# A change to a kernel

A Trainium2 kernel in raw Bass. Each change is traced through the code before it is run; then its result is given, and at the end why.

## The inputs

From the reference program:

~~~python
D_MODEL = 1024
BATCH = 1
SEQ = 256
DEPTH = 2
HEAD_DIM = 64
N_HEADS_A = 4
N_HEADS_B = 4
N_HEADS_C = 4
N_HEADS_D = 4
N_KV_D = 2
DIFF_DIM = HEAD_DIM // 2
IDX_HEADS = 8
IDX_DIM = 64
TOPK_MAX = 256
WINDOW = 128
BLOCK = 128
D_FF = 4 * D_MODEL
D_PLE = 256
ROPE_THETA = 10000.0
EPS = 1e-6
NEG_INF = -1e30
MIX_WIDTH = (N_HEADS_A + N_HEADS_B + N_HEADS_C + N_HEADS_D) * HEAD_DIM
SPLIT_WIDTHS = (
    N_HEADS_A * HEAD_DIM, N_HEADS_A * HEAD_DIM, N_HEADS_A * HEAD_DIM,
    IDX_HEADS * IDX_DIM, IDX_DIM, IDX_HEADS,
    N_HEADS_B * HEAD_DIM, N_HEADS_B * HEAD_DIM, N_HEADS_B * HEAD_DIM,
    N_HEADS_B,
    N_HEADS_C * HEAD_DIM, N_HEADS_C * HEAD_DIM, N_HEADS_C * HEAD_DIM,
    N_HEADS_D * HEAD_DIM, N_KV_D * HEAD_DIM, N_KV_D * HEAD_DIM,
)
D_IN = sum(SPLIT_WIDTHS)
D_MIX = D_MODEL
A_DIM = D_MIX // 4
A_GROUPS = 4
A_CHUNK = 128
B_HEAD_DIM = 128
B_DIM = D_MIX // 2
B_HEADS = B_DIM // B_HEAD_DIM
B_CONV = 4
B_CHUNK = 64
C_HEAD_DIM = 64
C_QBLOCK = 128
def setup_inputs(seed=0):
    out = dict(first_inputs(seed))
    for name, value in second_inputs(seed + 1).items():
        if name != "x":
            out[name + "_2"] = value
    return out
def setup_inputs(seed=0):
    import zlib
    import numpy as np
    out = dict(_drawn_inputs(seed))
    spreads = {}
    factors = {'lambda_q2': 3.304,
     'a_ln_g_2': 25.028,
     'a_ln_b_2': 28.665,
     'a_bs_2': 7.547,
     'b_norm_g_2': 14.982}
    for name, (base, spread) in spreads.items():
        noise = np.random.default_rng([zlib.crc32(name.encode()), seed]).standard_normal(out[name].shape)
        drawn = base * np.exp(spread * noise) if base else spread * noise
        out[name] = __import__('jax').numpy.asarray(drawn.astype(out[name].dtype))
    for name, factor in factors.items():
        out[name] = (out[name] * factor).astype(out[name].dtype)
    return out
~~~

## The kernel

This version passes the check below. Parts that the changes do not touch are left out, as marked.

~~~python
import math
from contextlib import ExitStack
import numpy as np
import concourse.bass as bass
from concourse import mybir
F32 = mybir.dt.float32
F32R = mybir.dt.float32r
I32 = mybir.dt.int32
U32 = mybir.dt.uint32
ALU = mybir.AluOpType
ACT = mybir.ActivationFunctionType
AX_X = mybir.AxisListType.X
P = 128
D = 1024
S = 256
NTB = S // P
# ... lines 17 to 25 left out
A_Q, A_K, A_V, A_IQ, A_IK, A_IW = 0, 256, 512, 768, 1280, 1344
B_Q, B_K, B_V, B_F = 1352, 1608, 1864, 2120
C_Q, C_K, C_V = 2124, 2380, 2636
D_Q, D_K, D_V, D_IN = 2892, 3148, 3276, 3404
# ... lines 30 to 43 left out
H = 3
# ... lines 45 to 70 left out
    for tb in range(NTB):
# ... lines 72 to 95 left out
        self.sem, self.made, self.seen = sem, 0, {}
    def next(self, who, n=1):
        self.seen[who] = self.seen.get(who, 0) + n
        return self.seen[who]
def build(nc, at, n_const, const_d, w, out_d):
    ctx = ExitStack()
    def sb(name, shape, dt=F32):
        return ctx.enter_context(nc.sbuf_tensor(name, shape, dt))
    def sig(name):
        return Signal(ctx.enter_context(nc.semaphore(name)))
# ... lines 106 to 114 left out
    XN = sb("XN", [P, NTB, D])
# ... lines 116 to 131 left out
    G = ctx.enter_context(nc.psum_tensor("G", [P, 4, 512], F32))
    T = [ctx.enter_context(nc.psum_tensor(f"T{i}", [P, 512], F32)) for i in range(2)]
    Sp = ctx.enter_context(nc.psum_tensor("Sp", [P, 2, 512], F32))
    def c(name):
        o, n = at[name]
        return C[:, o:o + n]
# ... lines 138 to 160 left out
    iws, cums = small(16).rearrange("p (t h) -> p t h", t=2), small(8).rearrange("p (t h) -> p t h", t=2)
# ... lines 162 to 168 left out
    PROJ = ar(0, NTB * D_IN).rearrange("p (t n) -> p t n", t=NTB)
    o = NTB * D_IN
    QKT = ar(o, 21 * S).rearrange("p (b s) -> p b s", b=21)
# ... lines 172 to 176 left out
    PT = ar(o, 1024).rearrange("p (k m t) -> p k m t", k=2, m=4)
    o += 1024
    NMB = ar(o, 1536)
    NMB0 = ar(o, 512).rearrange("p (h s) -> p h s", h=4)
    NMB1 = ar(o + 512, 1024).rearrange("p (h s) -> p h s", h=4)
# ... lines 182 to 189 left out
    LF = sb("LF", [P, NTB, 4])
    GL = sb("GL", [P, NTB, 4])
    BETA = sb("BETA", [P, NTB, 4])
    ROT = sb("ROT", [P, 384])
    RCOS = ROT[:, 0:128].rearrange("p (t n) -> p t n", t=2)
    RSIN = ROT[:, 128:256].rearrange("p (t n) -> p t n", t=2)
    RCOS32 = ROT[:, 256:320].rearrange("p (t n) -> p t n", t=2)
    RSIN32 = ROT[:, 320:384].rearrange("p (t n) -> p t n", t=2)
# ... lines 198 to 278 left out
    g_dve, g_act = sig("g_taken_dve"), sig("g_taken_act")
# ... lines 280 to 285 left out
    dstep, astep, pstep = sig("dve_step"), sig("act_step"), sig("pool_step")
    a2d, d2a = sig("act_to_dve"), sig("dve_to_act")
    d2p, p2d = sig("dve_to_pool"), sig("pool_to_dve")
    d2pe = sig("dve_to_pe")
    a2pe = sig("act_to_pe")
    pe2d, pe2a = sig("pe_to_dve"), sig("pe_to_act")
    p2pe = sig("pool_to_pe")
    scores, taken = sig("scores_ready"), sig("scores_taken")
    maxed, probs, comb = sig("max_ready"), sig("probs_ready"), sig("diff_ready")
    pv_done, o_ready = sig("pv_ready"), sig("o_ready")
# ... lines 296 to 301 stand in the diff
    m_flag, f_out, f_r, f_p = sig("overflow_flag"), sig("result_ready"), sig("final_dve"), sig("final_pool")
    m_chunk, m_silu, m_hb = sig("e_chunk"), sig("e_silu"), sig("e_hidden")
    m_tf, m_tt = [sig("e_t_full0"), sig("e_t_full1")], [sig("e_t_taken0"), sig("e_t_taken1")]
    m_th = [sig("e_t_high0"), sig("e_t_high1")]
    m_p, m_g, m_gd, m_ga = sig("e_slots"), sig("e_gathered"), sig("e_gather_taken_dve"), sig("e_gather_taken_act")
# ... lines 307 to 313 stand in the diff
        ins.then_inc(s.sem, 1)
        s.made += 1
        eng.wait_ge(s.sem, s.made)
# ... lines 317 to 367 left out
    def _(sp):
# ... lines 369 to 387 left out
        for tb in range(NTB):
            sp.dma_start(X[:, tb, :], w["x"][0, tb * P:(tb + 1) * P, :]).then_inc(x_loaded[tb].sem, 16)
        for n, use in enumerate(TILES):
# ... lines 391 to 395 left out
            width = sum(x[2] for x in use)
# ... lines 397 to 424 left out
        for tb in range(NTB):
            sp.wait_ge(f_out.sem, tb + 1)
            sp.dma_start(out_d[0, tb * P:(tb + 1) * P, :], XN[:, tb, :]).then_inc(out_done.sem, 16)
        sp.wait_ge(out_done.sem, 16 * NTB)
    ORDER = [0, 2, 1, 3]
    def maps(kind, j=0):
        if kind == "a":
            return [(64 * (h % 2), h // 2, 2 + h // 2, 64, A_V + 64 * h, h) for h in ORDER]
        if kind == "b":
            return [(64 * (h % 2), 9 + h // 2, 11 + h // 2, 64, B_V + 64 * h, h) for h in ORDER]
        if kind == "c":
            return [(32 * i, 13 + j, 15 + j, 32, C_V + 64 * (2 * j + i // 2), i // 2) for i in ORDER]
# ... lines 437 to 443 stand in the diff
    def dot_map(buf, tb, h):
        nk = P * (tb + 1)
        return buf[:, (h % 2) * 512 + (h // 2) % (4 // (tb + 1)) * nk:][:, 0:nk]
    O_COL = {"a": 0, "b": 256, "c": 512, "d": 768, "e": 768}
    QK_COLS = [A_Q, A_Q + 128, A_K, A_K + 128, A_IQ, A_IQ + 128, A_IQ + 256, A_IQ + 384, ("twice", A_IK),
               B_Q, B_Q + 128, B_K, B_K + 128, C_Q, C_Q + 128, C_K, C_K + 128, D_Q, D_Q + 128, ("twice", D_K), ("twice", D_K + 64)]
# ... lines 450 to 455 stand in the diff
    N_ROWS = 16 * 2
    @block.tensor
    def _(pe):
        n_t, n_x = [0, 0], [0, 0]
        t_free = [None, None]
        made = {"dve": 0, "act": 0}
# ... lines 462 to 472 left out
        def banks_free(banks):
            d, a = max(need[b][0] for b in banks), max(need[b][1] for b in banks)
            if d:
                pe.wait_ge(g_dve.sem, d)
            if a:
                pe.wait_ge(g_act.sem, a)
# ... lines 479 to 483 left out
        def bank_free_t(i):
            if t_free[i]:
                pe.wait_ge(t_free[i][0].sem, t_free[i][1])
# ... lines 487 to 495 left out
        def all_evacuated():
            for i in range(2):
                bank_free_t(i)
# ... lines 499 to 519 left out
        def transposed_in(src, ready, part, between=None):
# ... lines 521 to 525 left out
            first = weights()
# ... lines 527 to 532 left out
            part(first, 0, 1).then_inc(w_used.sem, 1)
# ... lines 534 to 546 left out
        def product_rows(ah, al, n_tiles, by, first=0, times=1):
# ... lines 548 to 554 left out
                        last.then_inc(g_half.sem, 1)
                last.then_inc(w_used.sem, 1)
            chunk_made(range(4), by, times)
        def product_tokens(src, ready, by, between=None, times=1):
# ... lines 559 to 565 stand in the diff
                if u >= 2:
                    pe.wait_ge(taken.sem, taken.seen["pe0"] + u - 1)
                out = g_map(u, nk)
                mp = maps(kind, j)
                for n, m in enumerate(ORDER):
                    p0, qb, kb, kd = mp[m][:4]
                    if kind == "c" and n == 2:
                        last.then_inc(pe_own.sem, 1)
                        pe_own.made += 1
                        pe.wait_ge(pe_own.sem, pe_own.made)
# ... lines 576 to 578 left out
            def prob_transposes(u):
                kind, j, tb = us[u]
# ... lines 581 to 589 left out
            def values(u, base):
                kind, j, tb = us[u]
# ... lines 592 to 596 left out
                for m in range(n):
                    vcol, head = mp[m][4:]
                    for kb in range(tb + 1):
                        last = pe.matmul(Sp[:, u % 2, head * 64:(head + 1) * 64], pt[:, kb, m, :], v_of(kb, vcol),
                                         start=(kb == 0), stop=(kb == tb))
                last.then_inc(pv_done.sem, 1)
            taken.seen.setdefault("pe0", 0)
            base = o_ready.seen.get("pe", 0)
            logits(0)
            logits(1)
            for u in range(len(us)):
                prob_transposes(u)
# ... lines 609 to 614 stand in the diff
        for l in range(DEPTH):
            def xn_block(tb):
                pe.wait_ge(xn_ready.sem, xn_ready.next("pe"))
            first_cols(XN, xn_block, IN_CHUNKS[0][1] - IN_CHUNKS[0][0], [0, 1], ("dve", "act"))
            sp2 = Sp[:, :, :].rearrange("p b n -> p (b n)")
# ... lines 620 to 627 stand in the diff
                            else:
                                src = PROJ[:, tb, col:col + P]
                            pairs.append((T[b % 2][:, k * 256 + tb * P:k * 256 + tb * P + P], src))
                    transposes(b % 2, pairs)
            def index_dots(r):
                tb, h0, n = DOTS[r]
                if r:
                    pe.wait_ge(idx_taken.sem, len(DOTS) * l + r)
                for h in range(h0, h0 + n):
                    p0 = 64 * (h % 2)
                    last = pe.matmul(dot_map(sp2, tb, h), QKT[p0:p0 + 64, 4 + h // 2, tb * P:(tb + 1) * P], QKT[p0:p0 + 64, 8, 0:P * (tb + 1)],
                                     start=True, stop=True)
                last.then_inc(idx_s.sem, 1)
            for i, (n0, n1) in enumerate(IN_CHUNKS):
# ... lines 642 to 644 left out
                if i == 2 and l == 0:
                    pe.wait_ge(rows_loaded.sem, N_ROWS)
                    transposes(0, [(T[0][:, 0:N_TAPS], TAPS), (T[0][:, N_TAPS:N_TAPS + 8], ABS)])
                if i == 3:
                    pe.wait_ge(d2pe.sem, d2pe.next("pe"))
# ... lines 650 to 675 stand in the diff
            def hidden(ch):
                pe.wait_ge(hb_ready.sem, hb_ready.next("pe"))
                for j in range(2):
                    transposes(j, [(T[j][:, k * 256 + tb * P:k * 256 + tb * P + P],
# ... lines 680 to 695 left out
            rows_tile(embed, 2, PLETh, PLETl, 0, 2, 0, Sp).then_inc(pe2a.sem, 1)
# ... lines 697 to 700 left out
            def x_block(tb):
                pe.wait_ge(d2pe.sem, d2pe.next("pe"))
            product_tokens(X, x_block, ("act",), embed_second, NTB)
        def dilated_logits(u):
# ... lines 705 to 708 left out
            for m in ORDER:
                p0, qb, kb, kd = mp[m][:4]
# ... lines 711 to 720 left out
        def dilated_values(u):
# ... lines 722 to 724 left out
            for m in range(4):
                vcol, head = maps("e")[m][4:]
# ... lines 727 to 730 left out
        for l in range(DEPTH):
            first_cols(X, x_block, IN2_CHUNKS[0][1] - IN2_CHUNKS[0][0], [0, 1], ("act",))
            ones = c("upper1")[:, P:2 * P]
            for q, i in enumerate(SEQ2):
                n0, n1 = IN2_CHUNKS[i]
                b = 2 * (q % 2)
                if 1 <= i <= 3:
                    banks_free([b, b + 1])
                    out = G[:, b:b + 2, :].rearrange("p b (m s) -> p (b m) s", m=2)
                    for j in range(2):
                        sh, sl = weights()
                        wh, wl = slot_cols_of(ring_hi, sh, 512), slot_cols_of(ring_lo, sl, 512)
                        for m in range(4):
                            ms_ = slice(m * P, (m + 1) * P)
                            for k in range(4):
                                first = j == 0 and k == 0
# ... lines 747 to 755 left out
                if i == 2:
# ... lines 757 to 760 left out
                    last.then_inc(pe2d.sem, 1)
                if i in (3, 5):
                    if i == 3:
                        pe.wait_ge(d2pe.sem, d2pe.next("pe"))
# ... lines 765 to 769 left out
                if i == 6:
                    pe.wait_ge(d2pe.sem, d2pe.next("pe"))
# ... lines 772 to 783 left out
                    last.then_inc(pe2d.sem, 1)
# ... lines 785 to 790 left out
                    last.then_inc(pe2d.sem, 1)
# ... lines 792 to 796 left out
            last.then_inc(pe2d.sem, 1)
# ... lines 798 to 802 left out
            for tb in range(NTB):
                if tb == 0:
                    pe.wait_ge(d2pe.sem, d2pe.next("pe"))
# ... lines 806 to 811 left out
            for lv in range(1, LEVELS):
                pe.wait_ge(p2pe.sem, p2pe.next("pe"))
                for tb in range(NTB):
                    if lv > 1:
                        pe.wait_ge(d2pe.sem, d2pe.next("pe", 1 + tb))
# ... lines 817 to 821 left out
                for tb in range(NTB):
                    if lv > 1 and tb == 1:
                        pe.wait_ge(d2pe.sem, d2pe.next("pe"))
                    if lv < LEVELS - 1:
# ... lines 826 to 829 left out
                        last.then_inc(pe2d.sem, 1)
# ... lines 831 to 834 left out
                    last.then_inc(pe2d.sem, 1)
# ... lines 836 to 907 left out
        for tb in range(NTB):
# ... lines 909 to 921 left out
        last = pe.matmul(Sp[:, 1, 16:24], ones, ANY[:, 1, :], start=False, stop=True)
        last.then_inc(pe2d.sem, 1)
# ... lines 924 to 1003 left out
        for tb in range(NTB):
# ... lines 1005 to 1011 left out
    def _(act):
# ... lines 1013 to 1025 left out
        def met(n, ahead=H - 1):
            n_use["act"] += n
            high_parts(n_use["act"] + ahead)
# ... lines 1029 to 1034 left out
        def evac(dst):
            t1()
            n = dst.free_size()
            nc.scalar.activation(dst, T[1][:, 0:n].rearrange("p (k s) -> p k s", k=dst.shape[1]), ACT.Copy).then_inc(t_taken[1].sem, 1)
        def high_evac(i, dst):
            n_x[i] += 1
            act.wait_ge(x_full[i].sem, n_x[i])
            nc.scalar.activation(dst, T[i][:, :].rearrange("p (k s) -> p k s", k=dst.shape[1]), ACT.Copy).then_inc(x_hi[i].sem, 1)
# ... lines 1043 to 1048 left out
        def mean_square(src, tb):
            nc.scalar.activation(XN[:, tb, :], src, ACT.Square, scale=D ** -0.5, accum_out=ssq[:, tb:tb + 1]).then_inc(s_ssq.sem, 1)
# ... lines 1051 to 1058 left out
        def mean_squares_of_x():
            for tb in range(NTB):
                act.wait_ge(d2a.sem, d2a.next("act"))
                mean_square(X[:, tb, :], tb)
        def units(us, lbuf, pt):
            def exps(u):
                kind, j, tb = us[u]
                nk = P * (tb + 1)
                act.wait_ge(maxed.sem, maxed.next("act"))
                if kind == "d":
                    nc.scalar.activation(esk[:, u % 2, :], esk[:, u % 2, :], ACT.Exp)
                for m in range(4):
                    last = nc.scalar.activation(lbuf[:, u % 2, m, 0:nk], lbuf[:, u % 2, m, 0:nk], ACT.Exp,
                                                bias=nmx[:, u % 2, m:m + 1], accum_out=rsum[:, u % 2, m:m + 1])
                last.then_inc(probs.sem, 1)
            exps(0)
            exps(1)
            for u in range(len(us)):
                if us[u][2] == 1:
# ... lines 1078 to 1083 stand in the diff
            if l:
                mean_squares_of_x()
            else:
# ... lines 1087 to 1089 left out
            for tb in range(NTB):
                if l == 0:
                    high_parts(tb + 1)
                    if tb:
                        act.wait_ge(d2a.sem, d2a.next("act"))
                        nc.scalar.activation(SN[:, :, :], KK_[:, :, :], ACT.Sin)
                        nc.scalar.activation(SH[:, :, :], KK_[:, :, :], ACT.Sin, scale=0.5).then_inc(a2d.sem, 1)
# ... lines 1097 to 1099 left out
            for i, (n0, n1) in enumerate(IN_CHUNKS):
                full(2, H - 1 if i < IN_N - 1 else 0)
                nc.scalar.activation(PROJ[:, 1, n0:n1], G[:, 2 * (i % 2) + 1, 0:n1 - n0], ACT.Copy).then_inc(g_act.sem, 1)
                if i == 2 and l == 0:
                    act.wait_ge(d2a.sem, d2a.next("act"))
                    nc.scalar.activation(RWh[:, :, :], RW[:, :, :], ACT.Copy)
                    nc.scalar.activation(lamt, lamt, ACT.Exp).then_inc(a2d.sem, 1)
# ... lines 1107 to 1124 stand in the diff
            mean_squares_of_x()
            token_evac()
            for ch in range(9):
                if ch < 8:
                    full(2)
                    b = 2 * (ch % 2)
                    nc.scalar.activation(HB[:, ch % 2, :, :], G[:, b:b + 2, :], ACT.Relu).then_inc(g_act.sem, 1)
# ... lines 1132 to 1137 left out
            for tb in range(NTB):
# ... lines 1139 to 1142 left out
                nc.scalar.activation(PLR[:, tb, :], Sp[:, :, :].rearrange("p b n -> p (b n)"), ACT.Copy).then_inc((a2d if tb else a2pe).sem, 1)
                block_evac(tb)
            met(4)
            for tb in range(NTB):
# ... lines 1147 to 1150 left out
                nc.scalar.activation(XN[:, tb, :], G[:, 2 * tb:2 * tb + 2, :].rearrange("p b n -> p (b n)"), ACT.Sigmoid).then_inc(g_act.sem, 1)
        for l in range(DEPTH):
            token_evac()
            def norms(o_):
# ... lines 1155 to 1157 left out
                nc.scalar.activation(sq, sq, ACT.Exp, scale=-0.5).then_inc(a2d.sem, 1)
            def conv_silu(g):
                act.wait_ge(d2a.sem, d2a.next("act"))
# ... lines 1161 to 1171 left out
            for q, i in enumerate(SEQ2):
# ... lines 1173 to 1175 left out
                if i in (0, 4):
# ... lines 1177 to 1179 left out
                    last.then_inc(g_act.sem, 1)
                elif i <= 3:
                    nc.scalar.activation(PAD[:, 4 * (i - 1) + 2:4 * i, 3:], G[:, b + 1, :].rearrange("p (m s) -> p m s", m=2), ACT.Copy).then_inc(g_act.sem, 1)
                else:
                    o_ = BA2 + (n0 - 2560)
                    nc.scalar.activation(P2[:, 1, o_:o_ + n1 - n0], G[:, b + 1, 0:n1 - n0], ACT.Copy).then_inc(g_act.sem, 1)
# ... lines 1186 to 1190 left out
                if i == 5:
                    norms(1024)
                    act.wait_ge(d2a.sem, d2a.next("act"))
# ... lines 1194 to 1197 left out
                    nc.scalar.activation(GL[:, :, :], GL[:, :, :], ACT.Ln, bias=c("one")).then_inc(a2d.sem, 1)
                if i == 6:
                    conv_silu(2)
                    act.wait_ge(d2a.sem, d2a.next("act"))
# ... lines 1202 to 1206 left out
                    nc.scalar.activation(DT, DT, ACT.Exp).then_inc(a2d.sem, 1)
# ... lines 1208 to 1234 left out
            nc.scalar.activation(WTs[:, :, :], Sp[:, :, :].rearrange("p b (i t) -> p (b i) t", i=4), ACT.Copy).then_inc(a2pe.sem, 1)
# ... lines 1236 to 1262 left out
        act.wait_ge(d2a.sem, d2a.next("act"))
        nc.scalar.activation(PR[:, :, 0:1], PR[:, :, 0:1], ACT.Exp).then_inc(a2d.sem, 1)
        def gather_act(i):
            act.wait_ge(m_g.sem, i + 1)
            nc.scalar.activation(xgTh[:, :, :], Sp[:, :, :].rearrange("p b (k j) -> p (b k) j", k=4), ACT.Copy).then_inc(m_ga.sem, 1)
# ... lines 1268 to 1270 left out
        def expert_act(i):
# ... lines 1272 to 1278 left out
            def hidden_e(ch):
                k = ch % 2
                act.wait_ge(m_tf[k].sem, 6 * i + (ch // 2 + 1))
                nc.scalar.activation(hEh[:, 2 * ch:2 * ch + 2, :], T[k][:, 0:2 * P].rearrange("p (k j) -> p k j", k=2), ACT.Copy).then_inc(m_th[k].sem, 1)
# ... lines 1283 to 1317 left out
    def _(dve):
# ... lines 1319 to 1321 left out
        def do(ins, s=None):
            step(dve, ins, s or dstep)
# ... lines 1324 to 1331 left out
        def met(n, ahead=H - 1):
            n_use["dve"] += n
            low_parts(n_use["dve"] + ahead)
# ... lines 1335 to 1337 left out
        def low_evac(i, dst, high):
            n_x[i] += 1
            dve.wait_ge(x_hi[i].sem, n_x[i])
            v.tensor_tensor(dst, T[i][:, :].rearrange("p (k s) -> p k s", k=dst.shape[1]), high.bitcast(F32), ALU.subtract).then_inc(x_taken[i].sem, 1)
# ... lines 1342 to 1349 left out
        def evac(dst):
            t0()
            n = dst.free_size()
            do(v.tensor_copy(dst, T[0][:, 0:n].rearrange("p (k s) -> p k s", k=dst.shape[1])), t_taken[0])
# ... lines 1354 to 1360 left out
        def rope(x, cos, sin, heads, width, ra, rb):
            xv = x.rearrange("p (h d) -> p h d", h=heads)
            n = heads * width
            a, b = ra[:, 0:n].rearrange("p (h d) -> p h d", h=heads), rb[:, 0:n].rearrange("p (h d) -> p h d", h=heads)
            hw = width // 2
            do(v.tensor_tensor(a, xv, cos.unsqueeze(1).to_broadcast([P, heads, width]), ALU.mult))
            do(v.tensor_tensor(b[:, :, 0:hw], xv[:, :, hw:], sin[:, 0:hw].unsqueeze(1).to_broadcast([P, heads, hw]), ALU.mult))
            do(v.tensor_tensor(b[:, :, hw:], xv[:, :, 0:hw], sin[:, hw:].unsqueeze(1).to_broadcast([P, heads, hw]), ALU.mult))
            return v.tensor_tensor(xv, a, b, ALU.add)
# ... lines 1370 to 1382 left out
        def units(us, lbuf, pt, nm_of, scale_of, nlam, between=None):
            def masked(u):
                kind, j, tb = us[u]
# ... lines 1386 to 1395 left out
            def weigh(u):
                kind, j, tb = us[u]
# ... lines 1398 to 1409 left out
            def out(u):
                kind, j, tb = us[u]
# ... lines 1412 to 1445 left out
        def rotations():
            dve.wait_ge(a2d.sem, a2d.next("dve"))
# ... lines 1448 to 1460 left out
        def parameters():
            dve.wait_ge(a2d.sem, a2d.next("dve"))
# ... lines 1463 to 1469 left out
        for l in range(DEPTH):
# ... lines 1471 to 1482 left out
            def rotate(col, heads, width):
                cos, sin = (RCOS32, RSIN32) if width == 32 else (RCOS, RSIN)
                for tb in range(NTB):
                    do(rope(PROJ[:, tb, col:col + heads * width], cos[:, tb, :], sin[:, tb, :], heads, width, ROPE_A, ROPE_B))
            def add_dots(r, s=None):
                tb, h0, n = DOTS[r]
                sc = NMA[:, tb, 0:P * (tb + 1)]
                dve.wait_ge(idx_taken.sem, len(DOTS) * l + r + 1)
                for h in range(h0, h0 + n):
                    d = dot_map(DOT_R, tb, h)
                    if h == 0:
                        do(v.tensor_scalar(sc, d, iws[:, tb, 0:1], None, ALU.mult))
                    else:
                        do(v.scalar_tensor_tensor(sc, d, iws[:, tb, h:h + 1], sc, ALU.mult, ALU.add), s if h == h0 + n - 1 else None)
# ... lines 1497 to 1502 stand in the diff
                if i == 1 and l == 0:
                    lambda_sums()
                if i == 2 and l == 0:
                    t0()
                    do(v.tensor_copy(COLS[:, :], T[0][:, 0:N_TAPS + 8]), t_taken[0])
# ... lines 1508 to 1510 left out
                if i == 2:
                    rotate(A_IQ, 9, 64)
                    do(v.tensor_scalar(iws, PROJ[:, :, A_IW:A_IW + 8], IDX_HEADS ** -0.5 * HD ** -0.5, None, ALU.mult))
                    for tb in range(NTB):
                        do(v.tensor_copy(IKD[:, 0, tb, :].rearrange("p (r d) -> p r d", r=2),
                                         PROJ[:, tb, A_IK:A_IK + 64].unsqueeze(1).to_broadcast([P, 2, 64])), d2pe if tb else None)
                if i == 3:
                    for b in (0, 2, 4):
                        evac(QKT[:, 2 * b:2 * b + 2, :])
# ... lines 1520 to 1542 stand in the diff
                sc = NMA[:, tb, 0:nk]
                nm = c("nm")[:, 2 * P - nk:2 * P]
                n = TOPK // 8
                if first == 0:
                    do(v.tensor_tensor(sc, sc, nm, ALU.subtract))
                for _ in range(first, last):
# ... lines 1549 to 1553 left out
            def between(u):
# ... lines 1555 to 1559 left out
                elif u == 6:
                    sq = AT_[:, 0:4, :].rearrange("p (t i) n -> p t (i n)", t=2)
                    oc = XN[:, :, 512:768]
                    do(v.tensor_tensor(sq, oc, oc, ALU.mult))
                    do(v.tensor_reduce(ms8, AT_[:, 0:4, :].rearrange("p i (j n) -> p (i j) n", j=2), AX_X, ALU.add))
# ... lines 1565 to 1570 stand in the diff
                        oh = XN[:, tb, 512:768].rearrange("p (h d) -> p h d", h=4)
                        do(v.tensor_tensor(oh, oh, r8[:, 4 * tb:4 * tb + 4].unsqueeze(2).to_broadcast([P, 4, 64]), ALU.mult))
                        do(v.tensor_tensor(oh, oh, p_sub[:, l, :].unsqueeze(1).to_broadcast([P, 4, 64]), ALU.mult))
            def nm_of(kind, tb):
                nk = P * (tb + 1)
                if kind == "b":
                    return (NMB0 if tb == 0 else NMB1)
                m = NMA[:, tb, 0:nk] if kind == "a" else c("nm_slide" if kind == "d" else "nm")[:, 2 * P - nk:2 * P]
# ... lines 1579 to 1584 left out
            for ch in range(9):
                if ch < 8:
                    met(2)
                    dve.wait_ge(g_act.sem, l * G_ACT + IN_N + ch + 1)
# ... lines 1589 to 1599 left out
            dve.wait_ge(a2d.sem, a2d.next("dve"))
            for tb in range(NTB):
                dve.wait_ge(g_act.sem, l * G_ACT + IN_N + 8 + 1 + tb)
# ... lines 1603 to 1627 left out
        for l in range(DEPTH):
# ... lines 1629 to 1633 left out
            def dilated_masked(u):
                nk = P * (u + 1)
                nm = c(f"nm_dil{u}").unsqueeze(1)
# ... lines 1637 to 1671 left out
            for q, i in enumerate(SEQ2):
# ... lines 1673 to 1683 left out
                dve.wait_ge(g_act.sem, DEPTH * G_ACT + l * len(IN2_CHUNKS) + q + 1)
# ... lines 1685 to 1693 left out
                    do(v.tensor_tensor(WST, T[0][:, :].rearrange("p (g t) -> p g t", g=4), c("upper1")[:, 0:P].unsqueeze(1).to_broadcast([P, 4, P]), ALU.mult),
                       t_taken[0])
                    conv(range(0, 4), d2a)
                if i == 2:
                    conv(range(4, 8), d2a)
                    dve.wait_ge(pe2d.sem, pe2d.next("dve"))
# ... lines 1700 to 1705 left out
                if i == 5:
# ... lines 1707 to 1709 left out
                    dve.wait_ge(a2d.sem, a2d.next("dve"))
                    do(v.scalar_tensor_tensor(CV[:, 0:4, :].rearrange("p b s -> p (b s)"), CV[:, 0:4, :].rearrange("p b s -> p (b s)"), DK ** -0.5,
                                              SQ[:, 0:1024], ALU.mult, ALU.mult))
                    dve.wait_ge(a2d.sem, a2d.next("dve"))
                    do(v.tensor_tensor(CV[:, 4:8, :].rearrange("p b s -> p (b s)"), CV[:, 4:8, :].rearrange("p b s -> p (b s)"), SQ[:, 1024:2048], ALU.mult))
                    dve.wait_ge(a2d.sem, a2d.next("dve"))
                    do(v.scalar_tensor_tensor(GL[:, :, :], LF[:, :, :], 0.0, GL[:, :, :], ALU.max, ALU.add))
                    do(v.scalar_tensor_tensor(GL[:, :, :], GL[:, :, :], -1.0, ea4.unsqueeze(1).to_broadcast([P, NTB, 4]), ALU.mult, ALU.mult), d2pe)
                if i == 6:
# ... lines 1719 to 1721 left out
                    dve.wait_ge(pe2d.sem, pe2d.next("dve"))
# ... lines 1723 to 1730 left out
            dve.wait_ge(a2d.sem, a2d.next("dve"))
# ... lines 1732 to 1777 left out
            for n in range(2 * NTB):
# ... lines 1779 to 1781 left out
                if n:
                    dve.wait_ge(pe2d.sem, pe2d.next("dve"))
# ... lines 1784 to 1786 left out
                if n < 2 * NTB - 1:
                    dve.wait_ge(pe2d.sem, pe2d.next("dve"))
# ... lines 1789 to 1822 left out
        dve.wait_ge(pe2d.sem, pe2d.next("dve"))
        do(v.tensor_copy(LG, Sp[:, 0, 0:16].rearrange("p (t e) -> p t e", t=2)))
        for tb in range(NTB):
# ... lines 1826 to 1828 left out
        for tb in range(NTB):
# ... lines 1830 to 1834 left out
        dve.wait_ge(pe2d.sem, pe2d.next("dve"))
# ... lines 1836 to 1842 left out
        def tokens_low():
            v.tensor_tensor(xgTl[:, :, :], Sp[:, :, :].rearrange("p b (k j) -> p (b k) j", k=4), xgTh[:, :, :].bitcast(F32), ALU.subtract).then_inc(m_gd.sem, 1)
        def add_back(i, tb):
            dve.wait_ge(m_sc.sem, i * 2 + (tb + 1))
            dve.wait_ge(m_acc.sem, i * 2 + (tb + 1))
            v.scalar_tensor_tensor(ACC[:, tb, :], Sp[:, :, :].rearrange("p b n -> p (b n)"), CW[:, tb, bass.ds(i, 1)], ACC[:, tb, :],
                                   ALU.mult, ALU.add).then_inc(m_acc.sem, 1)
# ... lines 1850 to 1853 left out
        dve.wait_ge(a2d.sem, a2d.next("dve"))
# ... lines 1855 to 1857 left out
        for tb in range(NTB):
# ... lines 1859 to 1864 left out
        def result_low():
            v.tensor_tensor(YBl[:, :], G[:, 2:4, :].rearrange("p b n -> p (b n)"), YBh[:, :].bitcast(F32), ALU.subtract).then_inc(m_y.sem, 1)
        def expert_dve(i):
            def low_part(j):
                q, m = (U0 + j) % R, of_dve(e_floats(j))
                dve.wait_ge(w_hi.sem, i * USES_E + (U0 + j + 1))
                v.tensor_tensor(ring_lo[:, q, 0:m], ring[:, q, 0:m], ring_hi[:, (U0 + j) % H, 0:m].bitcast(F32), ALU.subtract).then_inc(w_lo.sem, 1)
            def hidden_e(ch):
                k = ch % 2
                dve.wait_ge(m_th[k].sem, i * ((NCH2 + 1 - k) // 2) + (ch // 2 + 1))
                v.tensor_tensor(hEl[:, 2 * ch:2 * ch + 2, :], T[k][:, 0:2 * P].rearrange("p (k j) -> p k j", k=2),
                                hEh[:, 2 * ch:2 * ch + 2, :].bitcast(F32), ALU.subtract).then_inc(m_tt[k].sem, 1)
# ... lines 1877 to 1908 left out
        for tb in range(NTB):
# ... lines 1910 to 1913 left out
    def _(pool):
# ... lines 1915 to 1934 left out
        def met(n, ahead=H - 1):
            n_lo[1] += n
            while n_lo[0] < min(n_lo[1] + ahead, U0):
                t = n_lo[0]
                n_lo[0] += 1
                m = floats_of(TILES[t])
# ... lines 1941 to 1954 stand in the diff
        def gains_loaded(q):
            pool.wait_ge(vec_loaded[q].sem, vec_loaded[q].made)
        gains(1, "norm_pre_mix", 0)
# ... lines 1958 to 1960 left out
        met(1)
        gains(0, "norm_post_mix", 0)
        for l in range(DEPTH):
            if l:
                gains_loaded(1)
# ... lines 1966 to 1976 stand in the diff
                                         PROJ[:, tb, col:col + 64].unsqueeze(1).to_broadcast([P, 2, 64]))
            last.then_inc(p2pe.sem, 1)
            gains(1, "norm_pre_mlp", l)
            asked(r8, ms8, 8)
            met(0)
# ... lines 1982 to 1995 left out
        for l in range(DEPTH):
            if l:
                pool.wait_ge(d2pe.sem, vec_free[2 * l - 1])
# ... lines 1999 to 2006 left out
            for lv in range(1, LEVELS):
# ... lines 2008 to 2010 left out
                g.tensor_tensor(MLV[lv % 2], MT, m, ALU.mult).then_inc(p2pe.sem, 1)
            pool.wait_ge(g_act.sem, DEPTH * G_ACT + (l + 1) * len(IN2_CHUNKS))
# ... lines 2013 to 2028 left out
            pool.wait_ge(d2pe.sem, vec_free[2 * l])
# ... lines 2030 to 2036 left out
        def expert_pool(i):
            for j in range(USES_E):
# ... lines 2039 to 2041 left out
                g.tensor_tensor(ring_lo[:, q, cs], ring[:, q, cs], ring_hi[:, (U0 + j) % H, cs].bitcast(F32), ALU.subtract).then_inc(w_lo_pool.sem, 1)
# ... lines 2043 to 2072 left out
~~~

## The check

Each version is built for the chip and then run in the instruction-level simulator with its race detector on. The run must end, and the outputs must be finite and agree with the reference within bounds. A version can fail by a data race, a semaphore race, a deadlock, NaN or inf, wrong values, a read of memory that it has not written, or a refusal by the build. The simulator fills memory that was never written with NaN and refuses most reads of bytes that still belong to an earlier tile. The race detector takes semaphore waits and drains, with what follows from them, as order. Queue order serves between TensorE's matmuls and transposes, except in the row-tile case below; on another engine it does not order a compute instruction's write after an earlier compute instruction's read, whatever the distance. It also counts as data races, when nothing orders them, two engines on one PSUM bank and 32-partition quadrant, reads included; two matmuls from different row tiles of one tiling mode into one bank and quadrant; and two Pool instructions in which different Q7 cores both read or both write the same 16 partitions, the cores being counted from each operand's start partition. A wait on an engine's compute instruction covers its earlier compute instructions. Most reads of SBUF or PSUM bytes last written under another tensor's name are refused, padding included.

## Change 1, to the kernel above

~~~diff
--- before.py
+++ after.py
@@ -296,6 +296,8 @@
     o_full = sig("state_outputs")
     o_ms, o_root = sig("output_mean_squares"), sig("output_roots")
     z_ready = sig("output_gates")
+    c_rotated = sig("differential_heads_rotated")
+    f_taken = sig("gate_sums_taken")
     idx_s, idx_taken = sig("index_dots"), sig("index_dots_taken")
     silu_ready, hb_ready = sig("silu_ready"), sig("hidden_ready")
     out_done = sig("out_written")
@@ -307,7 +309,7 @@
     m_yh, m_y = sig("e_y_high_part"), sig("e_y_taken")
     m_sc, m_acc = sig("e_scattered"), sig("e_added")
     n_use = {"pe": 0, "dve": 0, "act": 0}
-    g_dve_in = []
+    g_dve_in = [[], []]
     vec_free = []
     block = ctx.enter_context(nc.Block())
     def step(eng, ins, s):
@@ -437,7 +439,7 @@
         if kind == "d":
             return [(64 * (h % 2), 17 + h // 2, 19 + h // 2, 64, D_V + 64 * (h // 2), h) for h in ORDER]
         return [(64 * (h % 2), h // 2, 2 + h // 2, 64, C2 + 512 + 64 * h, h) for h in ORDER]
-    UNITS = [(kind, j, tb) for kind, js in (("b", 1), ("c", 2), ("d", 1), ("a", 1)) for j in range(js) for tb in range(NTB)]
+    UNITS = [(kind, j, tb) for kind, js in (("c", 2), ("b", 1), ("d", 1), ("a", 1)) for j in range(js) for tb in range(NTB)]
     UNITS2 = [("e", 0, tb) for tb in range(NTB)]
     DOTS = [(0, 0, 8), (1, 0, 4), (1, 4, 4)]
     DOT_R = PT.rearrange("p k m t -> p (k m t)")
@@ -450,6 +452,8 @@
     def g_map(u, nk):
         h = G[:, 2 * (u % 2):2 * (u % 2) + 2, :].rearrange("p b (m s) -> p (b m) s", m=2)
         return h[:, :, 0:nk]
+    QK_BLOCKS = [(0, 2), (2, 2), (4, 2), (6, 2), (8, 2), (10, 2), (12, 2), (14, 2), (16, 1), (17, 2), (19, 2)]
+    U_D = 3
     IN_N = len(IN_CHUNKS)
     G_ACT = IN_N + 8 + NTB
     N_LOADED = 16 * 13
@@ -559,7 +563,7 @@
             banks_free(range(4))
             transposed_in(src, ready, lambda slots, j, tb: rows_tile(slots, 2, xTh, xTl, 2 * j, KT, tb, g_of(tb)), between)
             product_rows(xTh, xTl, KT // 2, by, 2, times)
-        def units(us, qkt, pt, v_of, nmaps_of):
+        def units(us, qkt, pt, v_of, sliding_heads):
             def logits(u):
                 kind, j, tb = us[u]
                 nk = P * (tb + 1)
@@ -609,6 +613,8 @@
                 if u + 2 < len(us):
                     logits(u + 2)
                 values(u, base)
+                if u == U_D:
+                    sliding_heads()
             taken.seen["pe0"] += len(us)
             o_ready.seen["pe"] = base + len(us)
         pe.wait_ge(c_loaded[0].sem, 16)
@@ -620,8 +626,9 @@
             def qk_transposes(blocks):
                 for b in blocks:
                     pairs = []
-                    for k in range(2 if b < 10 else 1):
-                        col = QK_COLS[2 * b + k]
+                    first, n = QK_BLOCKS[b]
+                    for k in range(n):
+                        col = QK_COLS[first + k]
                         for tb in range(NTB):
                             if isinstance(col, tuple):
                                 src = IKD[:, {A_IK: 0, D_K: 1, D_K + 64: 2}[col[1]], tb, :]
@@ -650,26 +657,34 @@
                     qk_transposes(range(5))
                 if i == 4:
                     all_evacuated()
-                if i >= 4:
-                    index_dots(i - 4)
-            pe.wait_ge(d2pe.sem, d2pe.next("pe"))
-            qk_transposes(range(5, 8))
+                if i == 4:
+                    index_dots(0)
+                if i == 5:
+                    index_dots(1)
+                    pe.wait_ge(d2pe.sem, d2pe.next("pe"))
+                    banks_free([b, b + 1])
+                    all_evacuated()
+                    up = c("upper1")
+                    pe.matmul(G[:, b, 0:4], up[:, 0:P], LF[:, 0, :], start=True, stop=True)
+                    pe.matmul(G[:, b, 4:8], up[:, P:2 * P], LF[:, 0, :], start=True, stop=False)
+                    pe.matmul(G[:, b, 4:8], up[:, 0:P], LF[:, 1, :], start=False, stop=True)
+                    for h in range(4):
+                        gb = T[h // 2][:, (h % 2) * S:(h % 2 + 1) * S]
+                        pe.matmul(gb, LF[:, 0, h:h + 1].to_broadcast([P, P]), up, start=True, stop=False)
+                        last = pe.matmul(gb[:, P:2 * P], LF[:, 1, h:h + 1].to_broadcast([P, P]), up[:, 0:P], start=False, stop=True)
+                    last.then_inc(pe2d.sem, 1)
+                    t_free[0] = t_free[1] = (f_taken, l + 1)
+                    index_dots(2)
+            pe.wait_ge(c_rotated.sem, c_rotated.next("pe"))
+            qk_transposes(range(5, 9))
+            all_evacuated()
             banks_free(range(4))
-            up = c("upper1")
-            pe.matmul(G[:, 0, 0:4], up[:, 0:P], LF[:, 0, :], start=True, stop=True)
-            pe.matmul(G[:, 0, 4:8], up[:, P:2 * P], LF[:, 0, :], start=True, stop=False)
-            pe.matmul(G[:, 0, 4:8], up[:, 0:P], LF[:, 1, :], start=False, stop=True)
-            gb = G[:, 2:4, :].rearrange("p b (m s) -> p (b m) s", m=2)
-            for h in range(4):
-                pe.matmul(gb[:, h, :], LF[:, 0, h:h + 1].to_broadcast([P, P]), up, start=True, stop=False)
-                last = pe.matmul(gb[:, h, P:2 * P], LF[:, 1, h:h + 1].to_broadcast([P, P]), up[:, 0:P], start=False, stop=True)
-            last.then_inc(pe2d.sem, 1)
-            pe.wait_ge(p2pe.sem, p2pe.next("pe"))
-            qk_transposes(range(8, 11))
-            all_evacuated()
-            pe.wait_ge(d2pe.sem, d2pe.next("pe"))
             pe.wait_ge(idx_taken.sem, len(DOTS) * (l + 1))
-            units(UNITS, QKT, PT, lambda kb, vcol: PROJ[:, kb, vcol:vcol + 64], None)
+            def sliding_heads():
+                pe.wait_ge(p2pe.sem, p2pe.next("pe"))
+                qk_transposes(range(9, 11))
+                all_evacuated()
+            units(UNITS, QKT, PT, lambda kb, vcol: PROJ[:, kb, vcol:vcol + 64], sliding_heads)
             def o_block(tb):
                 pe.wait_ge(o_ready.sem, o_ready.seen["pe"] - 1 + tb)
             product_tokens(XN, o_block, ("dve",))
@@ -1078,6 +1093,8 @@
                     evac(pt[:, 1, 0:2 if us[u][0] == "c" else 4, :])
                 if u + 2 < len(us):
                     exps(u + 2)
+                if u == U_D:
+                    evac(QKT[:, 17:19, :])
                 if us is UNITS and u == 6:
                     met(0)
         for l in range(DEPTH):
@@ -1107,18 +1124,18 @@
                 if i == 3:
                     for b in (1, 3):
                         evac(QKT[:, 2 * b:2 * b + 2, :])
-                if i == 5:
+                for r in {4: (0,), 5: (1, 2)}.get(i, ()):
+                    act.wait_ge(idx_s.sem, idx_s.next("act"))
+                    if r:
+                        act.wait_ge(d2a.sem, d2a.next("act"))
+                    nc.scalar.activation(DOT_R, Sp[:, :, :].rearrange("p b n -> p (b n)"), ACT.Relu).then_inc(idx_taken.sem, 1)
+                if i == 4:
                     act.wait_ge(d2a.sem, d2a.next("act"))
                     step(act, nc.scalar.activation(GL[:, :, :], GL[:, :, :], ACT.Abs), astep)
                     step(act, nc.scalar.activation(GL[:, :, :], GL[:, :, :], ACT.Exp, scale=-1.0), astep)
                     nc.scalar.activation(GL[:, :, :], GL[:, :, :], ACT.Ln, bias=c("one")).then_inc(a2d.sem, 1)
-                if i >= 4:
-                    act.wait_ge(idx_s.sem, idx_s.next("act"))
-                    if i > 4:
-                        act.wait_ge(d2a.sem, d2a.next("act"))
-                    nc.scalar.activation(DOT_R, Sp[:, :, :].rearrange("p b n -> p (b n)"), ACT.Relu).then_inc(idx_taken.sem, 1)
-            for b in (5, 7, 9):
-                evac(QKT[:, 2 * b:2 * b + 2, :])
+            for b in (10, 14):
+                evac(QKT[:, b:b + 2, :])
             units(UNITS, L, PT)
             token_evac()
             mean_squares_of_product(4)
@@ -1497,6 +1514,7 @@
             for i, (n0, n1) in enumerate(IN_CHUNKS):
                 full(2, H - 1 if i < IN_N - 1 else 0)
                 do(v.tensor_copy(PROJ[:, 0, n0:n1], G[:, 2 * (i % 2), 0:n1 - n0]), g_dve)
+                g_dve_in[l].append(g_dve.made)
                 dve.wait_ge(g_act.sem, l * G_ACT + i + 1)
                 if i == 0:
                     rotate(A_Q, 8, 64)
@@ -1520,23 +1538,20 @@
                 if i == 4:
                     do(v.tensor_tensor(LF[:, :, :], PROJ[:, :, B_F:B_F + 4], p_bf[:, lsl].unsqueeze(1).to_broadcast([P, NTB, 4]), ALU.add))
                     do(v.tensor_copy(GL[:, :, :], LF[:, :, :]), d2a)
+                    add_dots(0, d2a)
                 if i == 5:
-                    rotate(C_Q, 16, 32)
-                    add_dots(0, d2a)
-            g_dve_in.append(g_dve.made)
-            dve.wait_ge(a2d.sem, a2d.next("dve"))
-            do(v.scalar_tensor_tensor(LF[:, :, :], LF[:, :, :], 0.0, GL[:, :, :], ALU.min, ALU.subtract), d2pe)
-            add_dots(1, d2a)
+                    dve.wait_ge(a2d.sem, a2d.next("dve"))
+                    do(v.scalar_tensor_tensor(LF[:, :, :], LF[:, :, :], 0.0, GL[:, :, :], ALU.min, ALU.subtract), d2pe)
+                    add_dots(1, d2a)
+                    dve.wait_ge(pe2d.sem, pe2d.next("dve"))
+                    do(v.tensor_copy(cums.rearrange("p t h -> p (t h)"), G[:, 2 * (i % 2), 0:8]))
+                    for h in range(4):
+                        gb = T[h // 2][:, (h % 2) * S:(h % 2 + 1) * S]
+                        do(v.scalar_tensor_tensor(NMB0[:, ORDER[h], :], gb[:, 0:P], cums[:, 0, h:h + 1], c("nm")[:, P:2 * P], ALU.subtract, ALU.add))
+                        do(v.scalar_tensor_tensor(NMB1[:, ORDER[h], :], gb, cums[:, 1, h:h + 1], c("nm"), ALU.subtract, ALU.add), f_taken if h == 3 else None)
+                    add_dots(2)
             evac(QKT[:, 12:14, :])
-            dve.wait_ge(pe2d.sem, pe2d.next("dve"))
-            do(v.tensor_copy(cums.rearrange("p t h -> p (t h)"), G[:, 0, 0:8]))
-            gb = G[:, 2:4, :].rearrange("p b (m s) -> p (b m) s", m=2)
-            for h in range(4):
-                do(v.scalar_tensor_tensor(NMB0[:, ORDER[h], :], gb[:, h, 0:P], cums[:, 0, h:h + 1], c("nm")[:, P:2 * P], ALU.subtract, ALU.add))
-                do(v.scalar_tensor_tensor(NMB1[:, ORDER[h], :], gb[:, h, :], cums[:, 1, h:h + 1], c("nm"), ALU.subtract, ALU.add), d2pe if h == 3 else None)
-            for b in (8, 10):
-                evac(QKT[:, 2 * b:min(2 * b + 2, 21), :])
-            add_dots(2)
+            evac(QKT[:, 16:17, :])
             do(v.tensor_copy(nsink.rearrange("p (i j) -> p i j", i=2), p_sink[:, lsl].rearrange("p (j i) -> p i j", i=2)))
             def choose(tb, first, last):
                 nk = P * (tb + 1)
@@ -1565,6 +1580,8 @@
                     do(v.tensor_scalar(ms8, ms8, 1.0 / HD, EPS, ALU.mult, ALU.add), d2p)
                 elif u == 7:
                     met(0)
+                if u == U_D:
+                    evac(QKT[:, 19:21, :])
                 elif u == 8:
                     dve.wait_ge(p2d.sem, p2d.next("dve"))
                     for tb in range(NTB):
@@ -1941,14 +1958,14 @@
                 cs = slice(of_dve(m), m)
                 pool.wait_ge(w_hi.sem, t + 1)
                 g.tensor_tensor(ring_lo[:, t % R, cs], ring[:, t % R, cs], ring_hi[:, t % H, cs].bitcast(F32), ALU.subtract).then_inc(w_lo_pool.sem, 1)
-        def rope(x, cos, sin, heads, width, a, b):
+        def rope(x, cos, sin, heads, width, a, b, s=None):
             xv = x.rearrange("p (h d) -> p h d", h=heads)
             a, b = a.rearrange("p (h d) -> p h d", h=heads), b.rearrange("p (h d) -> p h d", h=heads)
             hw = width // 2
             step(pool, g.tensor_tensor(a, xv, cos.unsqueeze(1).to_broadcast([P, heads, width]), ALU.mult), pstep)
             step(pool, g.tensor_tensor(b[:, :, 0:hw], xv[:, :, hw:], sin[:, 0:hw].unsqueeze(1).to_broadcast([P, heads, hw]), ALU.mult), pstep)
             step(pool, g.tensor_tensor(b[:, :, hw:], xv[:, :, 0:hw], sin[:, hw:].unsqueeze(1).to_broadcast([P, heads, hw]), ALU.mult), pstep)
-            step(pool, g.tensor_tensor(xv, a, b, ALU.add), pstep)
+            step(pool, g.tensor_tensor(xv, a, b, ALU.add), s or pstep)
         def gains(q, name, l):
             vec_loaded[q].made += 16
             pool.dma_start(VEC[:, q, :], w[name][l].partition_broadcast(P)).then_inc(vec_loaded[q].sem, 16)
@@ -1966,11 +1983,21 @@
                 rms()
                 gains(0, "norm_post_mix", l)
                 met(1)
-            met(2 * IN_N - 1, 0)
-            pool.wait_ge(g_dve.sem, g_dve_in[l])
+            for i, col in ((4, C_Q), (5, C_K)):
+                if i == 4:
+                    met(2 * (i + 1) - 1)
+                else:
+                    met(2 * (IN_N - 1 - 4), 0)
+                pool.wait_ge(g_dve.sem, g_dve_in[l][i])
+                pool.wait_ge(g_act.sem, l * G_ACT + i + 1)
+                for tb in range(NTB):
+                    rope(PROJ[:, tb, col:col + 256], RCOS32[:, tb, :], RSIN32[:, tb, :], 8, 32, XN[:, 0, 768:1024], XN[:, 1, 768:1024],
+                         c_rotated if (i == 5 and tb) else None)
+            pool.wait_ge(g_dve.sem, g_dve_in[l][IN_N - 1])
             pool.wait_ge(g_act.sem, l * G_ACT + IN_N)
             for tb in range(NTB):
-                rope(PROJ[:, tb, D_Q:D_Q + 384], RCOS[:, tb, :], RSIN[:, tb, :], 6, 64, XN[:, 0, 512:896], XN[:, 1, 512:896])
+                for col, heads in ((D_Q, 4), (D_K, 2)):
+                    rope(PROJ[:, tb, col:col + 64 * heads], RCOS[:, tb, :], RSIN[:, tb, :], heads, 64, XN[:, 0, 768:768 + 64 * heads], XN[:, 1, 768:768 + 64 * heads])
             for q, col in enumerate((D_K, D_K + 64)):
                 for tb in range(NTB):
                     last = g.tensor_copy(IKD[:, 1 + q, tb, :].rearrange("p (r d) -> p r d", r=2),
~~~

### Trace

1. Hunks in order.
   - Two signals are added: `c_rotated` and `f_taken`.
   - `g_dve_in` becomes one list per layer.
   - `UNITS` now runs c (0-3), b (4,5), d (6,7), a (8,9).
   - `QK_BLOCKS` and `U_D = 3` are added. PE `units` gains `sliding_heads`, and `qk_transposes` takes its first column and count from the table.
   - PE at i == 4/5: the dots move, and the gate sums go to G bank b plus T0/T1, then signal `pe2d`, with `t_free` set to `f_taken`.
   - PE tail: it waits on `c_rotated`, runs blocks 5-8, and does blocks 9-10 inside the units.
   - ACT: relus, GL chain and evacs are reordered.
   - DVE: the LF, NMB and the work of dots 1 and 2 moves into i == 5, that of dot 0 into i == 4; evacs change; `between` gains an evac.
   - Pool: rope takes a signal, and Pool now rotates C_Q/C_K as well as D, with scratch XN columns 768:1024.

2. Do the transposed blocks land where they are evacuated? `QK_COLS` has A 0-8, B_Q 9,10, B_K 11,12, C_Q 13,14, C_K 15,16, D_Q 17,18, D_K 19,20. Block 5 (10,11) goes to T1, 6 (12,13) to T0, 7 (14,15) to T1, 8 (16) to T0, 9 (17,18) to T1, 10 (19,20) to T0. ACT takes T1 into `QKT[10:12]`, `[14:16]`, then `[17:19]`. DVE takes T0 into `[12:14]`, `[16:17]`, then `[19:21]`. All 21 columns are covered, and the one-column block has free size 256 on both sides.

3. Does Pool rotate columns already evacuated? Three dots at i = 4, 5, 6 in the old code give IN_N = 7. `IN_CHUNKS` is left out. The old i == 5 code rotated through 2636, so chunk 5 covers C_K. C_Q ends at 2380. Chunks 5 and 6 hold at most 1024 columns, so chunk 4 ends at or after 3404 - 1024 = 2380. C_Q is therefore complete after chunk 4 whatever the split. Pool waits `g_dve_in[l][4]` and `g_act` at `l * G_ACT + 5`, then the pair for chunk 5.

4. Pool weights: could PE starve while Pool ropes? `met(1)` then `met(9)` with ahead 2 makes low parts for tiles 0-11, which is chunks 0-5. `met(4, 0)` brings the use count to 14 = 2*7, as before. Tile 11 needs `w_hi` 12, which ACT reaches at i = 4 (10 + 2). Tiles 12 and 13 need ACT's i = 5 call, whose high slots free as chunk 5 uses tiles 9 and 10. Pool waits only for chunk 4 between those, so no cycle forms.

5. Index dots and GL, layer 0.
   - PE i=4 issues dot 0.
   - ACT i=4: relu 0 gives `idx_taken` 1, then it waits d2a for the GL copy, runs Abs/Exp/Ln and signals a2d.
   - DVE i=4: GL copy (d2a), then `add_dots(0, d2a)` waiting `idx_taken` 1.
   - PE i=5: dot 1 waits 1, then it waits d2pe.
   - ACT i=5: relu 1 takes the d2a of add 0, giving `idx_taken` 2.
   - DVE i=5: a2d, LF with d2pe, add 1 on 2 with d2a, then the pe2d wait.
   - PE: gate sums, then dot 2 on `idx_taken` 2. ACT relu 2 uses the d2a of add 1. DVE add 2 waits 3.
   
   Every wait points to something already able to issue. Layer 1 adds 3 to each threshold.

6. Gate sums in PSUM. DVE reads `G[:, 2 * (i % 2), 0:8]`, bank 2 at i = 5. PE uses `b`, whose assignment lies in the omitted lines 642-644, as chunk i's first bank; the chunk is read from bank 2, so b = 2 is taken. `banks_free([b, b + 1])` holds the write until both evacuations of chunk 5. Does chunk 6 collide with DVE's read of bank 2? It writes banks 0 and 1. The next write of bank 2 is `logits(1)`, after block 5 or 6 has passed `bank_free_t` on `f_taken`. DVE raises `f_taken` at h == 3, after the stepped cums copy and every read of T.

7. Accumulation. In T0, h = 0 writes 256 columns with start, then adds to 128:256. h = 1 then starts in the same bank. The PSUM page says `first_mm` clears bits of the whole bank, not data, and h = 0's group is already closed. The same holds for G columns 0:4 and 4:8. `all_evacuated()` precedes T's overwrite.

8. Counts of shared signals. d2pe formerly carried LF and NMB, with two PE waits; now one of each remains. pe2d is still one per layer and p2pe one per layer, its wait moved into `sliding_heads`. `c_rotated` rises once per layer, at i == 5 and tb = 1. `f_taken` rises once per layer and matches `l + 1`. `g_dve_in` is filled in DVE's body, before Pool's body reads it.

9. Does the d unit see its keys? At u = 3 PE runs prob_transposes(3), logits(5), values(3), then blocks 9 and 10. `logits(6)` comes at u = 4, after `all_evacuated()`. ACT at u = 3: T1 probabilities, exps(5), then `QKT[17:19]`, the same T1 order. exps(5) needs maxed from scores already issued. DVE's call place of `between(3)` is in the omitted lines 1412-1445; anywhere behind that unit's own T0 evac it sits between the T0 evacs of units 3 and 4. The `elif u == 8` now hangs from `if u == U_D` and still fires at 8. `UNITS2` has two entries, so u == 3 never occurs there.

10. Pool scratch. XN columns 768:1024 were last read by PE's transposes, finished before chunk 4's results exist. DVE's outputs c (512:768) and b (256:512) are disjoint from it. The old 512:896 would have met c's outputs at unit 0, and the new range avoids that. d's outputs at 768 come after pv_done of unit 6, behind PE's p2pe wait. Each Pool op of `rope` is stepped, the `c_rotated` one too. The rearranges are 256 = 8*32, 256 = 4*64 and 128 = 2*64.

11. PT and Sp. DVE's `add_dots(2)` reads DOT_R, which is PT. ACT's write of `PT[:, 1]` follows exps, which follow maxed, issued later by DVE. Sp is reused by values after `idx_taken` 3(l+1). V columns of chunks 5 and 6 are covered by `banks_free(range(4))`.

12. NMB lifetime. It is now written at i = 5 and needed until the mask of unit 5, made by about u = 3. What else aliases that arena range is in omitted lines. The DVE rotations printed all end by i == 2. `between` at u == 6 uses AT_ after b's masks. No printed line overwrites NMB in that window, though the unseen part keeps some risk.

13. Row tiles with c first: `logits(0)` and `logits(1)` write banks evacuated and free, and the `pe_own` wait at n == 2 separates the row tiles that share a bank.

14. Weighing: no fault appears in the printed lines. The riskiest new access is the gate sums in T0/T1 and bank 2 beside chunk 6, closed by `t_free[0] = t_free[1] = (f_taken, l + 1)`. The remaining doubt is an arena alias of NMB. The forecast is that the version will pass.

Verdict before the run: it passes the check (chance of passing: 77 in 100).

### Result

The version passed the check.

## Why change 1 passed

A near version failed with a data race:

~~~text
RaceCondition: Single-core race (core 0)
WRITE(XN) without proper synchronization with prior op READ(XN) which is Pool instruction #49, but this WRITE is only synchronized with Pool instructions through #41.
Prior Instruction I-14932 :  PL TensorTensor wait:S[pool_step]>=24 out=[dt.float32@ARENA_set+6296:[[17472, 128], [1, 384]]] in=[dt.float32@XN_set+512:[[2048, 128], [1, 384]], dt.float32@XN_set+1536:[[2048, 128], [1, 384]]] op=AluOpType.add  update:S[pool_step]++1
Current Instruction I-11940 : DVE TensorCopy wait:S[pv_ready]>=1 out=[dt.float32@XN_set+512:[[2048, 128], [1, 128]]] in=[dt.float32@Sp_set:[[1024, 128], [1, 128]]]  update:S[o_ready]++1
~~~

From that version to this one:

~~~diff
--- before.py
+++ after.py
@@ -297,4 +297,5 @@
     o_ms, o_root = sig("output_mean_squares"), sig("output_roots")
     z_ready = sig("output_gates")
+    c_rotated = sig("differential_heads_rotated")
     f_taken = sig("gate_sums_taken")
     idx_s, idx_taken = sig("index_dots"), sig("index_dots_taken")
@@ -675,5 +676,5 @@
                     t_free[0] = t_free[1] = (f_taken, l + 1)
                     index_dots(2)
-            pe.wait_ge(p2pe.sem, p2pe.next("pe"))
+            pe.wait_ge(c_rotated.sem, c_rotated.next("pe"))
             qk_transposes(range(5, 9))
             all_evacuated()
@@ -1991,10 +1992,11 @@
                 pool.wait_ge(g_act.sem, l * G_ACT + i + 1)
                 for tb in range(NTB):
-                    rope(PROJ[:, tb, col:col + 256], RCOS32[:, tb, :], RSIN32[:, tb, :], 8, 32, XN[:, 0, 512:768], XN[:, 1, 512:768],
-                         p2pe if (i == 5 and tb) else None)
+                    rope(PROJ[:, tb, col:col + 256], RCOS32[:, tb, :], RSIN32[:, tb, :], 8, 32, XN[:, 0, 768:1024], XN[:, 1, 768:1024],
+                         c_rotated if (i == 5 and tb) else None)
             pool.wait_ge(g_dve.sem, g_dve_in[l][IN_N - 1])
             pool.wait_ge(g_act.sem, l * G_ACT + IN_N)
             for tb in range(NTB):
-                rope(PROJ[:, tb, D_Q:D_Q + 384], RCOS[:, tb, :], RSIN[:, tb, :], 6, 64, XN[:, 0, 512:896], XN[:, 1, 512:896])
+                for col, heads in ((D_Q, 4), (D_K, 2)):
+                    rope(PROJ[:, tb, col:col + 64 * heads], RCOS[:, tb, :], RSIN[:, tb, :], heads, 64, XN[:, 0, 768:768 + 64 * heads], XN[:, 1, 768:768 + 64 * heads])
             for q, col in enumerate((D_K, D_K + 64)):
                 for tb in range(NTB):
~~~

The risk is Pool's rope scratch inside XN, which attention outputs also use. `O_COL` puts c at 512, b at 256, d and a later ones at 768 and 0. With c units first in `UNITS`, DVE writes c outputs after `pv_ready` 1, while Pool may still be rotating D heads, because PE waits for `p2pe` only in `sliding_heads`, after unit 3's values.

In the near version the scratch was `XN[:, 0, 512:768]` and `XN[:, 0, 512:896]`. The message shows Pool's final add of the 384-wide D rope reading `XN_set+512`, and DVE's TensorCopy writing `XN_set+512`, 128 columns, with only `pv_ready` awaited. That write was ordered behind Pool through #41, the read was #49.

Here both ropes use columns from 768, at most `768:768 + 64 * heads`, ending at 1024; the D rope is split into 4 and 2 heads so that it fits. c (512:768) and b (256:512) never touch it. The first output at 768 is d's, from unit 6, whose logits PE issues after `pe.wait_ge(p2pe.sem, p2pe.next("pe"))`; that wait covers Pool's ropes. `c_rotated` lets PE start c units before the D ropes end, as the near version's first `p2pe` did. The rule, that a write needs a wait covering another engine's earlier read, comes from the check's statement and the message.

The trace in hindsight. The forecast was right. Step 10 decided it: disjoint columns for c and b, and PE's `p2pe` wait before d; it even named the overlap of 512:896 with c's outputs. One detail of step 4 is false: at two tiles a chunk, tile 9 belongs to chunk 4 and chunk 5 uses tiles 10 and 11, so the high slot for tile 12 (`t % H` with `H = 3`) frees with chunk 4 and only that for tile 13 with chunk 5. Its conclusion that no cycle forms stands. Step 3's bound recounts: 3404 - 1024 = 2380, the end of C_Q. Step 4's use counts recount too: 1 + 9 + 4 = 14. Step 6 took `b` as 2 from the left-out assignment; steps 9 and 12 left the call place of `between` and the arena aliases of NMB open. The pass settles those for the simulator only; the chip was not run.

To carry over. When units are reordered and another engine's scratch shares their output tensor, list the columns each unit writes and find, for each that overlaps the scratch, the wait that covers the scratch's last read.
